# A change to a kernel

A Trainium2 kernel in Tile for eight cores. Each change is traced through the code before it is run; then its result is given, and at the end why.

## The inputs

From the reference program:

~~~python
D_MODEL = 1024
BATCH = 1
SEQ = 2048
DEPTH = 1
CHUNK = 64
CONV_A_GROUPS = 8
CONV_A_GROUP_DIM = D_MODEL // 16
CONV_A_DIM = CONV_A_GROUPS * CONV_A_GROUP_DIM
CONV_A_WIDTH = 3
DN_HEADS = 4
DN_HEAD_DIM = D_MODEL // 8
DN_DIM = DN_HEADS * DN_HEAD_DIM
DN_CONV_WIDTH = 4
MIX_DIM = CONV_A_DIM + DN_DIM
IN_PROJ_DIM = 3 * CONV_A_DIM + 4 * DN_DIM + 2 * DN_HEADS
N_GROUPS = 4
EXPERTS_PER_GROUP = 8
N_EXPERTS = N_GROUPS * EXPERTS_PER_GROUP
TOP_K = 2
EXPERT_FF = D_MODEL // 2
MOE_BLOCK = 128
EPS = 1e-6
kernel_name = "hybrid_conv_deltanet_hmoe_block"
_drawn_inputs = setup_float32
def setup_float32(seed: int = 0) -> dict:
    key = jax.random.key(0)
    ks = jax.random.split(key, 18)
    f32 = jnp.float32
    def normal(k, shape, scale):
        return jax.random.normal(k, shape, f32) * scale
    def gain(k, shape):
        return 1.0 + 0.05 * jax.random.normal(k, shape, f32)
    dt = jnp.exp(jax.random.uniform(ks[7], (DEPTH, DN_HEADS), f32, math.log(1e-3), math.log(1e-1)))
    return {
        "x": normal(ks[0], (BATCH, SEQ, D_MODEL), 1.0),
        "mix_norm_g": gain(ks[1], (DEPTH, D_MODEL)),
        "w_in": normal(ks[2], (DEPTH, D_MODEL, IN_PROJ_DIM), D_MODEL ** -0.5),
        "conv_a_w": normal(ks[3], (DEPTH, CONV_A_WIDTH, CONV_A_DIM), CONV_A_WIDTH ** -0.5),
        "conv_a_norm_g": gain(ks[4], (DEPTH, CONV_A_DIM)),
        "dn_conv_w": normal(ks[5], (DEPTH, DN_CONV_WIDTH, 3 * DN_DIM), DN_CONV_WIDTH ** -0.5),
        "dn_a_log": jnp.log(jax.random.uniform(ks[6], (DEPTH, DN_HEADS), f32, 1.0, 16.0)),
        "dn_dt_bias": dt + jnp.log(-jnp.expm1(-dt)),
        "dn_norm_g": gain(ks[8], (DEPTH, DN_HEAD_DIM)),
        "w_out": normal(ks[9], (DEPTH, MIX_DIM, D_MODEL), MIX_DIM ** -0.5),
        "ffn_norm_g": gain(ks[10], (DEPTH, D_MODEL)),
        "router_group_w": normal(ks[11], (DEPTH, D_MODEL, N_GROUPS), D_MODEL ** -0.5),
        "router_expert_w": normal(ks[12], (DEPTH, D_MODEL, N_EXPERTS), D_MODEL ** -0.5),
        "w_gate": normal(ks[13], (DEPTH, N_EXPERTS, D_MODEL, EXPERT_FF), D_MODEL ** -0.5),
        "w_up": normal(ks[14], (DEPTH, N_EXPERTS, D_MODEL, EXPERT_FF), D_MODEL ** -0.5),
        "w_down": normal(ks[15], (DEPTH, N_EXPERTS, EXPERT_FF, D_MODEL), EXPERT_FF ** -0.5),
        "final_norm_g": gain(ks[16], (D_MODEL,)),
    }
def setup_float32(seed=0):
    import zlib
    import numpy as np
    out = dict(_drawn_inputs(seed))
    spreads = {}
    factors = {}
    for name, (base, spread) in spreads.items():
        noise = np.random.default_rng([zlib.crc32(name.encode()), seed]).standard_normal(out[name].shape)
        drawn = base * np.exp(spread * noise) if base else spread * noise
        out[name] = __import__('jax').numpy.asarray(drawn.astype(out[name].dtype))
    for name, factor in factors.items():
        out[name] = (out[name] * factor).astype(out[name].dtype)
    return out
def setup_inputs():
    return {k: jnp.asarray(v).astype(jnp.bfloat16) for k, v in setup_float32(0).items()}
~~~

## The kernel

This version passes the check below. Parts that the changes do not touch are left out, as marked.

~~~python
import ml_dtypes
import numpy as np
import concourse.bass as bass
from concourse import mybir
from concourse.libnrt import ArmIdentity
from concourse.replica_groups import get_dma_mask_from_physical
from concourse.kernels.custom_comms.mesh import tile_mesh_allgather_device, tile_mesh_einops_device
F32 = mybir.dt.float32
BF = mybir.dt.bfloat16
I32 = mybir.dt.int32
U32 = mybir.dt.uint32
AF = mybir.ActivationFunctionType
OP = mybir.AluOpType
AX = mybir.AxisListType
GROUPS = [list(range(8))]
BIG = 1.0e30
EPS = 1e-6
def input_shard_spec():
    e = ("core_a", "core_b", "hbm")
    return {
        "w_gate": (None, e, None, None),
        "w_up": (None, e, None, None),
        "w_down": (None, e, None, None),
    }
ARMS = 128
PLACE = {ArmIdentity(k, n=ARMS).logical: ArmIdentity(k, n=ARMS).pa for k in range(ARMS)}
def _route(src, dst):
    return get_dma_mask_from_physical(PLACE[src].phys % ARMS, PLACE[dst].phys % ARMS)
# ... lines 29 to 52 left out
def kernel(tc, ins, outs):
    nc = tc.nc
    out = outs[0]
    V, S, T, G = nc.vector, nc.scalar, nc.tensor, nc.gpsimd
# ... lines 57 to 69 left out
    hall = [nc.dram_tensor(f"hall{w}", [1024, 1024], BF) for w in range(2)]
    part = [nc.dram_tensor(f"part{w}", [1024 + 128, 1024], BF) for w in range(2)]
    pid = nc.sync.partition_id()
    vpid = nc.vector.partition_id()
    def row128(ap):
        return ap.rearrange("(n p) -> n p", p=128)
    with (
        tc.sbuf_pool(name="keep", bufs=1) as keep,
        tc.psum_pool(name="ps", bufs=8) as psp,
    ):
        def ps(shape, dt=F32):
            return psp.tile(shape, dt, name="bank", tag="bank")
        onesb = keep.tile([128, 128], BF, name="onesb")
        V.memset(onesb[:], 1.0)
        identt = keep.tile([128, 131], BF, name="identt")
        G.dma_start(out=identt[:], in_=d_identb[:, :])
        identb = identt[:, 0:128]
        vecA = keep.tile([56, 128], BF, name="vecA")
# ... lines 88 to 90 left out
        xs = keep.tile([128, 2, 1024], BF, name="xs")
# ... lines 92 to 94 left out
        xh = keep.tile([3, 1024], BF, name="xh")
        nc.sync.dma_start(out=xh[:], in_=x[bass.ds((pid * 256 + 2045) % 2048, 3), :])
        core = keep.tile([128, 2], F32, name="core")
        nc.sync.dma_start(out=core[:], in_=d_core[bass.ds(pid, 1), :].to_broadcast([128, 2]))
        vecB = keep.tile([17, 128], BF, name="vecB")
# ... lines 100 to 102 left out
        eps_t = keep.tile([128, 4], F32, name="eps_t")
# ... lines 104 to 106 left out
        ones32 = keep.tile([128, 128], F32, name="ones32")
        V.memset(ones32[:], 1.0)
        sel = keep.tile([128, sel_np.shape[1]], F32, name="sel")
        ident = sel[:, 0:128]
        ucum = sel[:, 128:256]
        selb = keep.tile([128, selb_np.shape[1]], BF, name="selb")
# ... lines 113 to 117 left out
        small = keep.tile([128, small_np.shape[1]], F32, name="small")
        w_out = keep.tile([128, 8, 1024], BF, name="w_out", tag="wout")
        wr_b = keep.tile([128, 8, 36], BF, name="wr_b")
        gf8 = keep.tile([8, 128], BF, name="gf8")
        gfb = keep.tile([128, 1024], BF, name="gfb")
        gfin = keep.tile([128, 1024], BF, name="gfin")
        wmoe = {}
        def silu2(out, e, src):
            S.activation(e, src, AF.Tanh, scale=0.5)
            V.scalar_tensor_tensor(out, e, 1.0, src, OP.add, OP.mult)
        def behind(i, after, reason):
            if after is not None:
                tc.add_manual_dep(i.ins, after.ins.name, mybir.DependencyInfo(mybir.DependencyClass.Sync, mybir.DependencyReason.DATA), reason=reason)
        def load_moe(names, into=None, eng=nc.sync, after=None, **kw):
            for j, nm in enumerate(names):
                kind, m = nm[:2], int(nm[2])
                src = {"wg": "w_gate", "wu": "w_up", "wd": "w_down"}[kind]
                kt = 4 if kind == "wd" else 8
                if into is None:
                    wmoe[nm] = keep.tile([128, kt, 4096 // kt], BF, name=nm, **kw)[:]
                else:
                    wmoe[nm] = into[:, j * 4096:j * 4096 + 4096].rearrange("p (k f) -> p k f", k=kt)
                i = eng.dma_start(out=wmoe[nm], in_=ins[src][0, m].rearrange("(k p) f -> p k f", p=128))
                behind(i, after, "rows of the first wave go first")
        with tc.sbuf_pool(name="p1", bufs=1) as p1, tc.sbuf_pool(name="wk", bufs=2) as wk, tc.manual_schedule(engines={nc.scalar.engine, nc.tensor.engine, nc.sync.engine}):
            xq = p1.tile([96, 32], BF, name="xq")
            nc.sync.dma_start(out=xq[:], in_=x[bass.ds((pid * 256 + 2045) % 2048, 3), :].rearrange("r (p f) -> (r p) f", f=32))
            wba = p1.tile([128, 8, 8], BF, name="wba")
            nc.sync.dma_start(out=wba[:], in_=w_in[:, 3584:3592].rearrange("(k p) n -> p k n", p=128))
            adt = p1.tile([128, 2, 4], BF, name="adt")
# ... lines 148 to 151 left out
            zt = p1.tile([128, 1024], BF, name="zt")
            G.memset(zt[:], 0.0)
            wt = {}
            def load_w(g):
                wt[g] = keep.tile([128, 8, 512], BF, name="win", tag="win", bufs=3)
                nc.sync.dma_start(out=wt[g][:], in_=w_in[:, g * 512:(g + 1) * 512].rearrange("(k p) n -> p k n", p=128))
# ... lines 158 to 162 left out
            st = p1.tile([128, 4], F32, name="st")
            V.memset(st[:], 1.0)
            warm2 = ps([128, 512])
            junk = wk.tile([128, 1024], BF, name="junk", tag="rs")
            vT_ps = ps([128, 56], BF)
            T.transpose(vT_ps[:], vecA[:], identb[0:56, 0:56])
            vT = keep.tile([128, 56], F32, name="vT")
# ... lines 170 to 172 left out
            diagq = keep.tile([128, 4, 4, 128], BF, name="diagq", tag="x2")
            diagk = keep.tile([128, 4, 8, 128], BF, name="diagk", tag="t16")
            def diag(j, n):
                return diagq[:, j, n, :] if n < 4 else diagk[:, j, n - 4, :]
            def mk_diag(n, eng):
                for j in range(4):
                    eng.tensor_scalar(diag(j, n), identb, vT[:, 8 + j * 12 + n:9 + j * 12 + n], None, OP.mult)
            for n in (4, 5, 6, 7, 0, 1):
                mk_diag(n, G)
            hn = keep.tile([128, 2, 1024], BF, name="hn", tag="t8", bufs=1)
            hT = p1.tile([128, 8, 260], BF, name="hT")
            rh = p1.tile([128, 4], F32, name="rh")
            hmask = p1.tile([96, 3], F32, name="hmask")
# ... lines 186 to 190 left out
            jh = wk.tile([128, 1024], BF, name="jh", tag="oo")
            V.scalar_tensor_tensor(jh[:], xs[:, 1, :], 1.0, xs[:, 1, :], OP.mult, OP.mult, accum_out=st[:, 1:2])
            jq = p1.tile([96, 32], F32, name="jq")
# ... lines 194 to 213 left out
            hx = p1.tile([128, 8, 4], F32, name="hx")
            V.tensor_tensor(hx[:, :, 0:3], tph[:, :, 0:3], vT[:, 0:8].unsqueeze(2).to_broadcast([128, 8, 3]), OP.mult)
            V.scalar_tensor_tensor(hT[:, :, 0:3], hx[:, :, 0:3], core[:, 0:1], rh[:, 0:3].unsqueeze(1).to_broadcast([128, 8, 3]), OP.mult, OP.mult)
            def proj(g, m):
                pp = ps([128, 260])
                for k in range(8):
                    T.matmul(pp[:, 0:259], lhsT=wt[g][:, k, m * 128:(m + 1) * 128], rhs=hT[:, k, 0:259], start=(k == 0), stop=(k == 7))
                return pp
            qkv = p1.tile([128, 12, 256], BF, name="qkv")
            pjs = {}
            sqs = {}
            def conv_p(n):
                pjs[n] = proj(3 + n // 4, n % 4)
            def conv_cp(n):
                pp = pjs[n]
                pjs[n] = wk.tile([128, 260], BF, name="pj", bufs=4)
                S.copy(pjs[n][:, 0:259], pp[:, 0:259])
            def conv_a(n):
                conv_p(n)
                conv_cp(n)
            def conv_b(n):
                cp = ps([128, 256])
                for j in range(4):
                    T.matmul(cp[:], lhsT=diag(j, n), rhs=pjs[n][:, j:j + 256], start=(j == 0), stop=(j == 3))
                th = wk.tile([128, 260], F32, name="th", tag="th")[:, 0:256]
                silu2(qkv[:, n, :], th, cp[:])
                if n < 8:
                    sqs[n] = wk.tile([128, 256], BF, name="sq", bufs=4)
                    V.tensor_tensor(sqs[n][:], qkv[:, n, :], qkv[:, n, :], OP.mult)
            ssp = {}
            def conv_c(n):
                if n % 4 == 0:
                    ssp[n // 4] = ps([128, 2, 4])
                for t in range(2):
                    T.matmul(ssp[n // 4][:, t, n % 4:n % 4 + 1], lhsT=sqs[n][:, t * 128:(t + 1) * 128], rhs=onesb[:, 0:1], start=True, stop=True)
            sm = p1.tile([128, 24, 8], F32, name="sm")
            def col(i):
                return sm[:, i, :]
            def col3(i):
                return sm[:, i, :].rearrange("p (t h) -> p t h", t=2)
# ... lines 254 to 258 left out
            ea = p1.tile([128, 4], F32, name="ea")
# ... lines 260 to 292 left out
            conv_p(9)
            def zero_part(w):
                nc.sync.dma_start(out=part[w][0:1024, :].rearrange("(t p) d -> p t d", p=128), in_=zt[:].unsqueeze(1).to_broadcast([128, 8, 1024]))
            zero_part(0)
# ... lines 297 to 299 left out
            def split3(c):
                r3 = p1.tile([128, 3, 8], BF, name=f"r3_{c}")
                V.tensor_copy(r3[:, 0, :], col(c))
                V.tensor_tensor(col(tmp), col(c), r3[:, 0, :], OP.subtract)
                V.tensor_copy(r3[:, 1, :], col(tmp))
                V.tensor_tensor(r3[:, 2, :], col(tmp), r3[:, 1, :], OP.subtract)
                return r3
# ... lines 307 to 311 left out
            pxa = keep.tile([128, 4096], BF, name="pxa", tag="pxa")
            pxb = keep.tile([128, 4096], BF, name="pxb", tag="pxb")
            def sub(tl, lo, n):
                return tl[:, lo:lo + 8 * n].rearrange("p (u f) -> p u f", u=8)
            DT = sub(pxa, 3072, 128)
            D = sub(pxb, 0, 128)
# ... lines 318 to 320 left out
            kd = keep.tile([128, 8, 128], BF, name="kd", tag="t8", bufs=1)
            def bc(c, t):
                return sm[:, c, t * 4:t * 4 + 4].unsqueeze(2).to_broadcast([128, 4, 128])
            Ln_ = sub(pxa, 2048, 128)
            AT = p1.tile([128, 8, 128], BF, name="AT")
            qd = p1.tile([128, 8, 128], BF, name="qd")
            ee = p1.tile([128, 2, 4, 128], F32, name="ee", tag="t4")
# ... lines 328 to 354 left out
            def prep_k():
                S.activation(col(tmp2), col(tmp2), AF.Exp)
                V.tensor_tensor(col(skb), col(tmp2), col(beta), OP.mult)
                V.tensor_tensor(col(tmp), col(skd), col(R1c), OP.subtract)
                S.activation(col(egl), col(skd), AF.Exp)
                S.activation(col(skd), col(tmp), AF.Exp)
            def prep_kt(t):
                us = slice(t * 4, t * 4 + 4)
                kps = ps([128, 4, 128], BF)
                for h in range(4):
                    T.transpose(kps[:, h, :], qkv[:, 4 + h, t * 128:(t + 1) * 128], identb)
                V.tensor_tensor(vbk[:, us, 128:256], kps[:], bc(skb, t), OP.mult)
                V.tensor_tensor(kd[:, us, :], kps[:], bc(skd, t), OP.mult)
            def prep_v(t):
                us = slice(t * 4, t * 4 + 4)
                kps = ps([128, 4, 128], BF)
                for h in range(4):
                    T.transpose(kps[:, h, :], qkv[:, 8 + h, t * 128:(t + 1) * 128], identb)
                V.tensor_tensor(vbk[:, us, 0:128], kps[:], bc(hb, t), OP.mult)
            r2s = {}
            def prep_r_p(t):
                r2s[t] = ps([128, 4, 128])
                for h in range(4):
                    u = t * 4 + h
                    for j in range(3):
                        T.matmul(r2s[t][:, h, :], lhsT=R2s[0][:, j, u:u + 1].to_broadcast([128, 128]), rhs=identb, start=(j == 0), stop=(j == 2))
            def prep_r(t):
# ... lines 382 to 386 left out
                e2, e3 = ee[:, t], wk.tile([128, 4, 128], F32, name="e3", tag="oo")[:]
# ... lines 388 to 395 left out
            def prep_q(t):
                us = slice(t * 4, t * 4 + 4)
                tsl = slice(t * 128, (t + 1) * 128)
                qk = ps([128, 4, 128])
                for h in range(4):
                    T.matmul(qk[:, h, :], lhsT=qkv[:, 4 + h, tsl], rhs=qkv[:, h, tsl], start=True, stop=True)
                V.tensor_tensor(AT[:, us, :], qk[:], ee[:, t], OP.mult)
            z2 = p1.tile([128, 4, 256], BF, name="z2")
            def z_tile(m, pp=None):
                pp = pp or proj(6, m)
                th = wk.tile([128, 260], F32, name="th", tag="th")[:, 0:256]
                silu2(z2[:, m, :], th, pp[:, 3:259])
            fill = [lambda: z_tile(0), lambda: conv_b(8), lambda: conv_b(9), lambda: prep_kt(0), lambda: conv_b(10), lambda: prep_kt(1), lambda: conv_b(11),
                    lambda: prep_v(0), lambda: z_tile(1), lambda: prep_v(1), lambda: z_tile(2), lambda: z_tile(3)]
            def filler():
                if fill:
                    fill.pop(0)()
            prep_k()
            conv_cp(10)
            conv_cp(11)
            def halves(ap, s, odd):
                return ap.rearrange("p u (b o s) -> p u b o s", o=2, s=s)[:, :, :, 1 if odd else 0, :]
            for l in range(7):
                s = 1 << l
                if l:
                    Q = sub(pxb, 1024 + l % 3 * 1024, 128)
                    G.tensor_copy(Q, identb.unsqueeze(1).to_broadcast([128, 8, 128]))
                else:
                    Q = DT
                mask = halves(selb[:, 256 + l * 128:384 + l * 128].unsqueeze(1).to_broadcast([128, 4, 128]), s, True)
                iod = halves(identb.unsqueeze(1), s, True)[:, 0]
                for t in range(2):
                    us = slice(t * 4, t * 4 + 4)
                    pq = ps([128, 4, 64 // s, s])
                    for h in range(4):
                        u = t * 4 + h
                        T.matmul(pq[:, h], lhsT=Ln_[:, u, :], rhs=halves(DT[:, u:u + 1, :], s, True)[:, 0] if l else iod, start=True, stop=l > 0)
                        if not l:
                            T.matmul(pq[:, h], lhsT=identb, rhs=iod, start=False, stop=True)
                    V.tensor_tensor(halves(Q[:, us, :], s, True), pq[:], mask, OP.mult)
# ... lines 436 to 440 left out
                for t in range(2):
# ... lines 442 to 448 left out
                    if l < 6:
                        p3 = ps([128, 4, 64 // s, s])
                        for h in range(4):
                            u = t * 4 + h
                            T.matmul(p3[:, h], lhsT=Q[:, u, :], rhs=halves(D[:, u:u + 1, :], s, False)[:, 0], start=True, stop=True)
                        (S.copy if l else V.tensor_copy)(halves(D[:, us, :], s, False), p3[:])
                filler()
            while fill:
                filler()
            load_w(2)
            uw = p1.tile([128, 8, 256], BF, name="uw", tag="t4b")
            for u2 in (0, 2, 1, 3):
                pu = ps([128, 2, 256])
                for i in range(2):
                    u = u2 * 2 + i
                    T.matmul(pu[:, i, :], lhsT=DT[:, u, :], rhs=vbk[:, u, :], start=True, stop=True)
                S.copy(uw[:, u2 * 2:u2 * 2 + 2, :], pu[:])
            M0 = p1.tile([128, 4, 128], BF, name="M0")
            N0 = p1.tile([128, 4, 128], BF, name="N0")
            M1T = p1.tile([128, 4, 128], BF, name="M1T", tag="M1T")
# ... lines 469 to 481 left out
            mn = p1.tile([128, 4, 256], BF, name="mn", tag="yT")
            for h in range(4):
# ... lines 484 to 486 left out
                T.matmul(pm[:, 128:256], lhsT=kd[:, 4 + h, :], rhs=uw[:, 4 + h, 0:128], start=False, stop=True)
                (S.copy if h % 2 == 0 else V.tensor_copy)(mn[:, h, :], pm[:])
            mnall = keep.tile([128, 8, 1024], BF, name="mnall", tag="t16")
            tile_mesh_allgather_device(tc, mnall[:], mn[:].rearrange("p h f -> p (h f)"), "R p f -> S p R f", replica_groups=GROUPS)
            mnv = mnall[:].rearrange("p r (h f) -> p r h f", h=4)
            Sall = keep.tile([128, 8, 512], BF, name="Sall", tag="t8", bufs=1)
            V.memset(Sall[:, 0, :], 0.0)
            def s_step(r):
                psd = ps([128, 2, 128])
                psa = ps([128, 2, 128])
                for h in range(2, 4):
                    T.matmul(psa[:, h - 2, :], lhsT=identb, rhs=mnv[:, r, h, 128:256], start=True, stop=False)
                    T.matmul(psa[:, h - 2, :], lhsT=mnv[:, r, h, 0:128], rhs=Sall[:, r, h * 128:(h + 1) * 128], start=False, stop=True)
                for h in range(2):
                    T.matmul(psd[:, h, :], lhsT=mnv[:, r, h, 0:128], rhs=Sall[:, r, h * 128:(h + 1) * 128], start=True, stop=True)
                S.copy(Sall[:, r + 1, 256:512].rearrange("p (h f) -> p h f", h=2), psa[:])
                V.tensor_tensor(Sall[:, r + 1, 0:256].rearrange("p (h f) -> p h f", h=2), psd[:], mnv[:, r, 0:2, 128:256], OP.add)
# ... lines 504 to 515 left out
            vB = keep.tile([128, 17], F32, name="vB")
            V.tensor_copy(vB[:], vB_ps[:])
            yc = [p1.tile([128, 4, 128], F32, name=f"yc{t}") for t in range(2)]
            phs = {}
            def a_hc_p(m2, t, g):
                pp = ps([128, 2, 131])
                for i in range(2):
                    m = m2 * 2 + i
                    for k in range(8):
                        T.matmul(pp[:, i, :], lhsT=wt[g][:, k, m * 128:(m + 1) * 128], rhs=hT[:, k, t * 128:t * 128 + 131], start=(k == 0), stop=(k == 7))
                phs[m2, t, g] = pp
            def a_hc_v(m2, t):
                ac = wk.tile([128, 2, 131], F32, name="ac", tag="th")
                S.copy(ac[:], phs[m2, t, 2][:])
                ch = wk.tile([128, 2, 131], F32, name="ch", tag="th")
                pin(t, V.tensor_tensor(ch[:], phs[m2, t, 0][:], ac[:], OP.mult))
                for i in range(2):
                    m = m2 * 2 + i
                    if t:
                        S.activation(yc[t][:, m, :], ch[:, i, 1:129], AF.Copy, scale=vB[:, m:m + 1])
                    else:
                        V.tensor_scalar(yc[t][:, m, :], ch[:, i, 1:129], vB[:, m:m + 1], None, OP.mult)
                    for j in range(1, 3):
                        V.scalar_tensor_tensor(yc[t][:, m, :], ch[:, i, 1 + j:129 + j], vB[:, 4 * j + m:4 * j + m + 1], yc[t][:, m, :], OP.mult, OP.add)
            def a_hc(m2, t):
                a_hc_p(m2, t, 0)
                a_hc_p(m2, t, 2)
                a_hc_v(m2, t)
            def pin(t, ins):
                if t:
                    tc.keep_in_program_order(ins)
            pbs = {}
            def a_b_p(t):
                pbs[t] = ps([128, 4, 128])
                for m in range(4):
                    for k in range(8):
                        T.matmul(pbs[t][:, m, :], lhsT=wt[1][:, k, m * 128:(m + 1) * 128], rhs=hT[:, k, 3 + t * 128:131 + t * 128], start=(k == 0), stop=(k == 7))
            def a_b_v(t):
                V.tensor_tensor(yc[t][:], yc[t][:], pbs[t][:], OP.mult)
            def a_b(t):
                a_b_p(t)
                a_b_v(t)
            def rstd_bc(src, n, lhs):
                sq = wk.tile([128, 4, 128], BF, name="sqn")
                S.activation(sq[:], src, AF.Square)
                pv = ps([128, 4, 128])
                T.matmul(pv[:], lhsT=lhs, rhs=sq[:], start=True, stop=True)
                def rest():
                    rs = wk.tile([128, 4, 128], F32, name="rs", tag="rs")
                    S.activation(rs[:], pv[:], AF.Ln, scale=1.0 / n, bias=eps_t[:, 0:1])
                    S.activation(rs[:], rs[:], AF.Exp, scale=-0.5)
                    return rs
                return rest
            def a_norm(t):
                rs = rstd_bc(yc[t][:], 64.0, blkb)()
                for m in range(4):
                    V.scalar_tensor_tensor(yT[:, m, t * 128:t * 128 + 128], yc[t][:, m, :], vB[:, 12 + m:13 + m], rs[:, m, :], OP.mult, OP.mult)
            yT = p1.tile([128, 8, 256], BF, name="yT", tag="yT")
            def lnq_cols():
                S.activation(col3(lnq), ssp[0][:], AF.Ln, bias=eps_t[:, 1:2])
                V.scalar_tensor_tensor(col(R2c), col(lnq), -0.5, col(Gc), OP.mult, OP.add)
                V.tensor_scalar(col(R2c), col(R2c), float(np.log(128.0 ** -0.5)), None, OP.add)
                return split3(R2c)
            BT = p1.tile([128, 2, 4, 128], BF, name="BT")
            Sin = p1.tile([128, 4, 128], BF, name="Sin")
            b1 = p1.tile([128, 4, 128], BF, name="b1", tag="M1T")
            hg = p1.tile([128, 1], F32, name="hg")
            V.tensor_scalar(hg[:], vB[:, 16:17], 0.5, None, OP.mult)
            def map_q(t):
                pb = ps([128, 4, 128])
                for h in range(4):
                    T.matmul(pb[:, h, :], lhsT=uw[:, t * 4 + h, 128:256], rhs=AT[:, t * 4 + h, :], start=True, stop=True)
                V.tensor_tensor(b1[:] if t else BT[:, 0], qd[:, t * 4:t * 4 + 4, :], pb[:], OP.subtract)
            def map_q2():
                pc = ps([128, 4, 128])
                for h in range(4):
                    T.matmul(pc[:, h, :], lhsT=M0[:, h, :], rhs=b1[:, h, :], start=True, stop=True)
                S.copy(BT[:, 1], pc[:])
            pos = {}
            def heads(t):
                pos[t] = ps([128, 4, 128])
                for h in range(4):
                    T.matmul(pos[t][:, h, :], lhsT=uw[:, t * 4 + h, 0:128], rhs=AT[:, t * 4 + h, :], start=True, stop=False)
                    if t:
                        T.matmul(pos[t][:, h, :], lhsT=N0[:, h, :], rhs=b1[:, h, :], start=False, stop=False)
                    T.matmul(pos[t][:, h, :], lhsT=Sin[:, h, :], rhs=BT[:, t, h, :], start=False, stop=True)
            def heads_out(t, rs):
                oo = wk.tile([128, 4, 128], F32, name="oo", tag="oo")
                V.scalar_tensor_tensor(oo[:], pos[t][:], hg[:, 0:1], rs[:], OP.mult, OP.mult)
                V.tensor_tensor(yT[:, 4:8, t * 128:t * 128 + 128], oo[:], z2[:, :, t * 128:t * 128 + 128], OP.mult)
            x2 = keep.tile([128, 2, 1024], F32, name="x2", tag="x2")
            xo = {}
            def out_proj(t, nh, ks):
                fresh = (t, nh) not in xo
                if fresh:
                    xo[t, nh] = ps([128, 512])
                for k in ks:
                    T.matmul(xo[t, nh][:], lhsT=yT[:, k, t * 128:(t + 1) * 128], rhs=w_out[:, k, nh * 512:(nh + 1) * 512], start=(fresh and k == ks[0]), stop=(not fresh and k == ks[-1]))
                if not fresh:
                    V.tensor_tensor(x2[:, t, nh * 512:(nh + 1) * 512], xo[t, nh][:], xs[:, t, nh * 512:(nh + 1) * 512], OP.add)
            st2 = keep.tile([128, 2], F32, name="st2")
            gfT = keep.tile([128, 8], F32, name="gfT")
            wr = keep.tile([128, 8, 36], F32, name="wr")
            lg = keep.tile([128, 2, 40], F32, name="lg")
            metaA = [keep.tile([128, 8, 4], F32, name=f"metaA{w}") for w in range(2)]
            def route_w():
                gps2 = ps([128, 128], BF)
                T.transpose(gps2[:, 0:8], gf8[:], identb[0:8, 0:8])
                V.tensor_copy(gfT[:], gps2[:, 0:8])
                V.tensor_tensor(wr[:], wr_b[:], gfT[:].unsqueeze(2).to_broadcast([128, 8, 36]), OP.mult)
                V.memset(lg[:], -BIG)
            def route(t, xT, junk2, pool):
                for kh in range(2):
                    tp = ps([128, 4, 128])
                    for k in range(4):
                        T.transpose(tp[:, k, :], x2[:, t, (kh * 4 + k) * 128:(kh * 4 + k + 1) * 128], ident)
                    if kh == 0:
                        V.tensor_copy(xT[:, kh * 4:kh * 4 + 4, :], tp[:])
                    else:
                        S.copy(xT[:, kh * 4:kh * 4 + 4, :], tp[:])
                S.activation(junk2, x2[:, t, :], AF.Square, accum_out=st2[:, t:t + 1])
                S.activation(st2[:, t:t + 1], st2[:, t:t + 1], AF.Ln, scale=1.0 / 1024, bias=eps_t[:, 0:1])
                S.activation(st2[:, t:t + 1], st2[:, t:t + 1], AF.Exp, scale=-0.5)
                yield
                pl = ps([128, 36])
                for k in range(8):
                    T.matmul(pl[:], lhsT=xT[:, k, :], rhs=wr[:, k, :], start=(k == 0), stop=(k == 7))
                V.tensor_scalar(lg[:, t, 0:4], pl[:, 0:4], st2[:, t:t + 1], None, OP.mult)
                V.tensor_scalar(lg[:, t, 8:40], pl[:, 4:36], st2[:, t:t + 1], None, OP.mult)
                meta = pool.tile([128, 4], F32, name="meta", bufs=1)
                m8 = pool.tile([128, 8], F32, name="m8", bufs=1)
                i8 = pool.tile([128, 8], U32, name="i8", bufs=1)
                sc = pool.tile([128, 8], F32, name="sc", bufs=1)
                V.max(m8[:], lg[:, t, 0:8])
                V.max_index(i8[:], m8[:], lg[:, t, 0:8])
                V.tensor_copy(sc[:, 0:1], i8[:, 0:1])
                V.tensor_scalar(sc[:, 1:2], m8[:, 0:1], -1.0, None, OP.mult)
                eg = pool.tile([128, 4], F32, name="eg", bufs=1)
                S.activation(eg[:], lg[:, t, 0:4], AF.Exp, bias=sc[:, 1:2], accum_out=sc[:, 2:3])
                ml = pool.tile([128, 32], F32, name="ml", bufs=1)
                V.tensor_scalar(ml[:], small[:, 48:80], sc[:, 0:1], -BIG, OP.not_equal, OP.mult)
                V.tensor_tensor(ml[:], ml[:], lg[:, t, 8:40], OP.add)
                v8 = pool.tile([128, 8], F32, name="v8", bufs=1)
                j8 = pool.tile([128, 8], U32, name="j8", bufs=1)
                V.max(v8[:], ml[:])
                V.max_index(j8[:], v8[:], ml[:])
                V.tensor_tensor(sc[:, 4:5], v8[:, 1:2], v8[:, 0:1], OP.subtract)
                yield
                S.activation(sc[:, 5:6], sc[:, 4:5], AF.Exp)
                V.tensor_copy(meta[:, 0:2], j8[:, 0:2])
                V.tensor_scalar(sc[:, 6:7], sc[:, 5:6], 1.0, sc[:, 2:3], OP.add, OP.mult)
                V.reciprocal(meta[:, 2:3], sc[:, 6:7])
                V.tensor_tensor(meta[:, 3:4], meta[:, 2:3], sc[:, 5:6], OP.mult)
                tile_mesh_einops_device(tc, metaA[t][:], meta[:], repeat="R p f -> S p R f", replica_groups=GROUPS, stream="meta")
                yield
            def send(t):
                h2 = xs[:, t, :]
                tc.keep_in_program_order(V.scalar_tensor_tensor(h2, x2[:, t, :], st2[:, t:t + 1], gfb[:], OP.mult, OP.mult))
                tile_mesh_einops_device(tc, hall[t][:, :].rearrange("(r p) d -> p r d", r=8), h2, repeat="R p d -> S p R d", replica_groups=GROUPS, stream="h")
            npass = keep.tile([1, 2], I32, name="npass")
            rows = keep.tile([1, 2], I32, name="rows")
            first = {}
            def slots(w, pool):
                mv = metaA[w][:].rearrange("p r f -> p f r")
                le = pool.tile([128, 2, 8], F32, name="le", bufs=1)
                first[w] = V.tensor_scalar(le[:], mv[:, 0:2, :], core[:, 1:2], None, OP.subtract)
                eq = pool.tile([128, 2, 4, 8], F32, name="eq", **({"tag": "sq", "bufs": 4} if pool is wk else {"bufs": 1}))
# ... lines 683 to 685 left out
                msk = pool.tile([128, 32], BF, name="msk", bufs=1)
# ... lines 687 to 690 left out
                tot = pool.tile([128, 2, 32], F32, name="tot", **({"tag": "sq", "bufs": 4} if pool is wk else {"bufs": 1}))
                V.tensor_copy(tot[:].rearrange("p a f -> p (a f)"), pr[:])
                inc = pool.tile([128, 32], F32, name="inc", bufs=1)
                V.tensor_tensor_scan(inc[:], small[:, 0:32], tot[:, 1, :], 0.0, OP.mult, OP.add)
                rk = pool.tile([128, 32], F32, name="rk", bufs=1)
                V.tensor_tensor(rk[:], inc[:], tot[:, 1, :], OP.subtract)
                V.tensor_tensor(rk[:], rk[:], tot[:, 0, :], OP.add)
                rsel = pool.tile([128, 2, 32], F32, name="rsel", **({"tag": "sq", "bufs": 4} if pool is wk else {"bufs": 1}))
                V.tensor_tensor(rsel[:], eqf, rk[:].unsqueeze(1).to_broadcast([128, 2, 32]), OP.mult)
                rc = keep.tile([128, 2, 8], F32, name=f"rc{w}")
                V.tensor_reduce(rc[:], rsel[:].rearrange("p c (m r) -> p c r m", m=4), AX.X, OP.add)
                ghi = pool.tile([128, 2, 8], BF, name="ghi", bufs=1)
                V.tensor_copy(ghi[:], mv[:, 2:4, :])
                glo = pool.tile([128, 2, 8], F32, name="glo", bufs=1)
                V.tensor_tensor(glo[:], mv[:, 2:4, :], ghi[:], OP.subtract)
                rv = keep.tile([128, 16, 4, 4], BF, name=f"rv{w}")
# ... lines 707 to 709 left out
                used = pool.tile([1, 4], F32, name="used", bufs=1)
                V.tensor_scalar(used[:], inc[0:1].rearrange("p (m r) -> p m r", r=8)[:, :, 7], 128.0, -1.0, OP.min, OP.add)
                V.tensor_scalar(used[:], used[:], 0.0, None, OP.max)
                usei = pool.tile([1, 4], I32, name="usei", bufs=1)
# ... lines 714 to 718 left out
                cmx = pool.tile([128, 1], F32, name="cmx", bufs=1)
                V.tensor_reduce(cmx[:], inc[:].rearrange("p (m r) -> p m r", r=8)[:, :, 7], AX.X, OP.max)
                over = pool.tile([128, 7], F32, name="over", bufs=1)
                V.tensor_scalar(over[:], small[:, 33:40], cmx[:, 0:1], None, OP.is_lt)
                ovs = pool.tile([128, 1], F32, name="ovs", bufs=1)
                V.tensor_reduce(ovs[:], over[:], AX.X, OP.add)
                V.tensor_copy(npass[:, w:w + 1], ovs[0:1, :])
                return rc, rv
            def table(rc, rv, ob, pool, sfx=""):
                for i in range(16):
# ... lines 729 to 732 left out
                sl = pool.tile([128, 4, 4], F32, name="sl" + sfx, bufs=1)
                V.tensor_copy(sl[:], pi[:])
                id1 = pool.tile([128, 4], F32, name="id1" + sfx, bufs=1)
                V.scalar_tensor_tensor(id1[:], sl[:, 0, :], -1.0, sl[:, 1, :], OP.add, OP.add)
                gidx = (pool if sfx == "x" else keep).tile([128, 4], I32, name="gidx" + sfx)
                V.tensor_scalar(gidx[:], id1[:], 0.0, None, OP.max)
                emp = pool.tile([128, 4], F32, name="emp" + sfx, bufs=1)
                V.tensor_scalar(emp[:], id1[:], 0.0, small[:, 80:81], OP.is_lt, OP.mult)
                sidx = (pool if sfx == "x" else keep).tile([128, 4], I32, name="sidx" + sfx)
                V.tensor_tensor(sidx[:], id1[:], emp[:], OP.add)
                gat = (pool if sfx == "x" else keep).tile([128, 4], F32, name="gat" + sfx)
                V.tensor_tensor(gat[:], sl[:, 2, :], sl[:, 3, :], OP.add)
                V.tensor_scalar(gat[:], gat[:], 0.5, None, OP.mult)
                return gidx, sidx, gat
            last = {}
            def gather(w, m, gidx, X):
                last[w] = G.indirect_dma_start(out=X, out_offset=None, in_=hall[w][:, :], in_offset=bass.IndirectOffsetOnAxis(ap=gidx[:, m:m + 1].bitcast(U32), axis=0))
                return X
            for i in range(6):
                if i < 4:
# ... lines 753 to 778 left out
            late = keep.tile([128, 8192], BF, name="late", tag="t16")
            load_moe(["wu2", "wd2"], into=late)
            scr = keep.tile([128, 4096], BF, name="scr", tag="pxb")
            xT0 = scr[:, 0:2048].bitcast(F32).rearrange("p (k f) -> p k f", k=8)
            ob0 = scr[:, 2048:4096].rearrange("p (i f) -> p i f", i=16)
            junk0 = wk.tile([128, 1024], BF, name="junk0", tag="rs")
            rt = route(0, xT0, junk0[:], wk)
            next(rt)
            prep_r_p(1)
            next(rt)
            next(rt)
            send(0)
            a_hc_p(1, 1, 0)
# ... lines 792 to 804 left out
            X0 = keep.tile([128, 4, 1024], BF, name="X0", tag="t8", bufs=1)
            Xs = {(0, m): gather(0, m, tab[0][0], X0[:, m, :]) for m in range(4)}
            heads_out(1, rs1)
            for nh in range(2):
# ... lines 809 to 817 left out
            zero_part(1)
        with tc.sbuf_pool(name="p2", bufs=1) as p2, tc.sbuf_pool(name="w2", bufs=2) as w2, tc.manual_schedule(engines={nc.scalar.engine, nc.tensor.engine, nc.gpsimd.engine}):
            shapes = {(w, m): T.shape_register(w * 4 + m) for w in range(2) for m in range(4)}
            zrow = p2.tile([1, 128], BF, name="zrow")
            G.memset(zrow[:], 0.0)
            def load_shapes(w):
                n = nc.values_load(rows[0:1, w:w + 1], engines=(nc.tensor.engine,), min_val=0, max_val=2 ** 31 - 1)
                T.move_shape([shapes[w, m] for m in range(4)], [[(1, ((n >> (7 * m)) & 127) + 1)] for m in range(4)])
            def gate_up(w, m, X, shape=None):
                def live(ap):
                    return ap if shape is None else ap.shape_from_register(shape)
                XT = w2.tile([128, 8, 128], BF, name="XT")
                for kh in range(2):
                    tp = ps([128, 4, 128], BF)
                    for k in range(4):
                        T.transpose(tp[:, k, :], X[:, (kh * 4 + k) * 128:(kh * 4 + k + 1) * 128], identb)
                    (V.tensor_copy if kh else S.copy)(XT[:, kh * 4:kh * 4 + 4, :], tp[:])
                pg = ps([128, 4, 128])
                pu = ps([128, 4, 128])
                if shape is not None:
                    for pp in (pg, pu):
                        T.matmul(pp[:], lhsT=zrow[:], rhs=zrow[:].unsqueeze(1).to_broadcast([1, 4, 128]), start=True, stop=True)
                for wn, pp in ((f"wg{m}", pg), (f"wu{m}", pu)):
                    for f in range(4):
                        for k in range(8):
                            T.matmul(live(pp[:, f, :]), lhsT=wmoe[wn][:, k, f * 128:(f + 1) * 128], rhs=live(XT[:, k, :]), start=(k == 0), stop=(k == 7))
                th = w2.tile([128, 4, 128], F32, name="th2")
                S.activation(th[:], pg[:], AF.Tanh, scale=0.5)
                V.scalar_tensor_tensor(th[:], th[:], 1.0, pg[:], OP.add, OP.mult)
                act = w2.tile([128, 4, 128], BF, name="act", bufs=3)
                V.tensor_tensor(act[:], th[:], pu[:], OP.mult)
                return act
            def down(w, m, act, sidx, gat):
                y = w2.tile([128, 1024], BF, name="y", bufs=4)
                for nh in range(2):
                    py = ps([128, 512])
                    for f in range(4):
                        T.matmul(py[:], lhsT=act[:, f, :], rhs=wmoe[f"wd{m}"][:, f, nh * 512:(nh + 1) * 512], start=(f == 0), stop=(f == 3))
                    if nh == 0:
                        S.activation(y[:, 0:512], py[:], AF.Copy, scale=gat[:, m:m + 1])
                    else:
                        V.tensor_scalar(y[:, 512:1024], py[:], gat[:, m:m + 1], None, OP.mult)
                G.indirect_dma_start(out=part[w][:, :], out_offset=bass.IndirectOffsetOnAxis(ap=sidx[:, m:m + 1].bitcast(U32), axis=0), in_=y[:], in_offset=None, compute_op=OP.add)
            def overflow(w, rc, rv):
                n = nc.values_load(npass[0:1, w:w + 1], min_val=0, max_val=7)
                with tc.If(n > 0):
                    with tc.For_i(0, n, 1):
                        V.tensor_scalar(rc[:], rc[:], -128.0, None, OP.add)
                        gi, si, ga = table(rc, rv, w2.tile([128, 16, 128], BF, name="ob", tag="ob"), w2, "x")
                        with tc.For_i(0, 4, 1) as m:
                            wgu = keep.tile([128, 2, 8, 512], BF, name="wgu", tag="wout")
                            buf = p2.tile([128, 8192], BF, name="buf", tag="finA")
                            wd = buf[:, 0:4096].rearrange("p (k f) -> p k f", k=4)
                            X = buf[:, 4096:5120]
                            XT = buf[:, 5120:6144].rearrange("p (k f) -> p k f", k=8)
                            act = buf[:, 6144:6656]
                            actT = buf[:, 6656:7168].rearrange("p (k f) -> p k f", k=4)
                            y = buf[:, 7168:8192]
                            for j, (dst, src) in enumerate(((wgu[:, 0], "w_gate"), (wgu[:, 1], "w_up"), (wd, "w_down"))):
                                nc.sync.dma_start(out=dst, in_=ins[src][0, bass.ds(m, 1)].rearrange("e (k p) f -> p (e k) f", p=128))
                            cix = w2.tile([128, 2], I32, name="cix")
                            cga = w2.tile([128, 1], F32, name="cga")
                            V.tensor_copy(cix[:, 0:1], gi[:, bass.ds(m, 1)])
                            V.tensor_copy(cix[:, 1:2], si[:, bass.ds(m, 1)])
                            V.tensor_copy(cga[:], ga[:, bass.ds(m, 1)])
                            G.indirect_dma_start(out=X, out_offset=None, in_=hall[w][:, :], in_offset=bass.IndirectOffsetOnAxis(ap=cix[:, 0:1].bitcast(U32), axis=0))
                            tp = ps([128, 8, 128], BF)
                            for k in range(8):
                                T.transpose(tp[:, k, :], X[:, k * 128:(k + 1) * 128], identb)
                            V.tensor_copy(XT, tp[:])
                            pp = [ps([128, 512]), ps([128, 512])]
                            for j in range(2):
                                for k in range(8):
                                    T.matmul(pp[j][:], lhsT=XT[:, k, :], rhs=wgu[:, j, k, :], start=(k == 0), stop=(k == 7))
                            th = X.bitcast(F32)
                            S.activation(th, pp[0][:], AF.Tanh, scale=0.5)
                            V.scalar_tensor_tensor(th, th, 1.0, pp[0][:], OP.add, OP.mult)
                            V.tensor_tensor(act, th, pp[1][:], OP.mult)
                            tq = ps([128, 4, 128], BF)
                            for f in range(4):
                                T.transpose(tq[:, f, :], act[:, f * 128:(f + 1) * 128], identb)
                            V.tensor_copy(actT, tq[:])
                            for nh in range(2):
                                py = ps([128, 512])
                                for f in range(4):
                                    T.matmul(py[:], lhsT=actT[:, f, :], rhs=wd[:, f, nh * 512:(nh + 1) * 512], start=(f == 0), stop=(f == 3))
                                V.tensor_scalar(y[:, nh * 512:(nh + 1) * 512], py[:], cga[:, 0:1], None, OP.mult)
                            G.indirect_dma_start(out=part[w][:, :], out_offset=bass.IndirectOffsetOnAxis(ap=cix[:, 1:2].bitcast(U32), axis=0), in_=y, in_offset=None, compute_op=OP.add)
            def warm(n):
                pw = ps([128, 512])
                for i in range(n):
                    T.matmul(pw[:], lhsT=onesb[:], rhs=onesb[:].unsqueeze(1).to_broadcast([128, 4, 128]), start=True, stop=True)
            rcvs = {}
            def combine(w):
                rcvs[w] = keep.tile([128, 2, 8, 512], BF, name="rcv", tag=("wout", "t16")[w])
                rcv = rcvs[w]
                with tc.collective(replica_groups=GROUPS, shared_outs=[rcv[:, nh] for nh in range(2)], sems=2, stream=f"a2a{w}") as cc:
                    incs = [cc.remote_dma_broadcast_einops(rcv[:, nh], part[w][0:1024, nh * 512:(nh + 1) * 512], remote_sem=cc.sems[nh], rearrange="R (S p) d -> S p R d", sizes={"p": 128}) for nh in range(2)]
                    for nh in range(2):
                        cc.wait_inc(cc.sems[nh], incs[nh], acquire=[rcv[:, nh]])
            st3 = p2.tile([128, 4], F32, name="st3")
            def final(t):
                rcv = rcvs[t]
                tc.keep_in_program_order(S.preload_act_table_set("natural_log_exp_and_others"))
                for nh in range(2):
# ... lines 923 to 926 left out
                    junk3 = w2.tile([128, 512], BF, name="junk3", tag="ob")
# ... lines 928 to 931 left out
                fin = w2.tile([128, 2, 512], BF, name="fin", tag="fin")
                if t == 0:
                    finA = p2.tile([128, 2, 8, 512], BF, name="finA", tag="finA")
                    dst = [finA[:, nh] for nh in range(2)]
                else:
                    dst = [keep.tile([128, 8, 512], BF, name="finB", tag="win", bufs=3)[:] for nh in range(2)]
                for nh in range(2):
                    V.scalar_tensor_tensor(fin[:, nh], x2[:, t, nh * 512:(nh + 1) * 512], st3[:, 2:3], gfin[:, nh * 512:(nh + 1) * 512], OP.mult, OP.mult)
                with tc.collective(replica_groups=GROUPS, shared_outs=dst, sems=2, stream=f"f{t}") as cc:
                    for arm in tc.SwitchCoreId([mybir.EngineType.Pool], n=ARMS):
                        me = arm.logical % 8
                        root = arm.logical - me
                        if me:
                            to = PLACE[root]
                            for nh in range(2):
                                cc.remote_dma(dst[nh][:, me, :], fin[:, nh], remote_sem=cc.sems[nh], pid=to.pnc, routing_id=to.rid, dma_engine_mask=_route(arm.logical, root))
                        else:
                            cc.wait_entry_barrier(synchronizes=dst)
                            for nh in range(2):
# ... lines 951 to 957 left out
            xT1 = w2.tile([128, 8, 128], F32, name="xT", tag="ob")
            junk1 = w2.tile([128, 1024], BF, name="junk2", tag="fin")
            acts = {}
            rt = route(1, xT1, junk1[:], w2)
            next(rt)
            acts[0, 0] = gate_up(0, 0, Xs[0, 0], shapes[0, 0])
            next(rt)
            next(rt)
            send(1)
            acts[0, 1] = gate_up(0, 1, Xs[0, 1], shapes[0, 1])
            seq = [(w, m) for w in range(2) for m in range(4)]
            for i in range(8):
                w, m = seq[i]
                if i > 0 and i + 1 < 8:
                    acts[seq[i + 1]] = gate_up(*seq[i + 1], Xs[seq[i + 1]], shapes[seq[i + 1]])
                if i == 1:
                    rcv1 = slots(1, w2)
                if i == 2:
                    tab.append(table(*rcv1, w2.tile([128, 16, 128], BF, name="ob", tag="ob"), w2, "1"))
                    for j in range(4):
                        Xs[1, j] = gather(1, j, tab[1][0], w2.tile([128, 1024], BF, name="X", bufs=4)[:])
# ... lines 979 to 989 left out
~~~

## The check

Each version is built for the chip and then run in the instruction-level simulator with its race detector on. The run must end, and the outputs must be finite and agree with the reference within bounds. A version can fail by a data race, a semaphore race, a deadlock, NaN or inf, wrong values, a read of memory that it has not written, or a refusal by the build. The simulator fills memory that was never written with NaN and refuses most reads of bytes that still belong to an earlier tile. Tile gives a tile its slot at its first write; tiles of one tag take their slots in the order in which the code first writes them, while other ready work may be reordered; a deadlock over slots is found when the kernel is built.

## Change 1, to the kernel above

~~~diff
--- before.py
+++ after.py
@@ -633,6 +633,7 @@
                         V.tensor_copy(xT[:, kh * 4:kh * 4 + 4, :], tp[:])
                     else:
                         S.copy(xT[:, kh * 4:kh * 4 + 4, :], tp[:])
+                yield
                 S.activation(junk2, x2[:, t, :], AF.Square, accum_out=st2[:, t:t + 1])
                 S.activation(st2[:, t:t + 1], st2[:, t:t + 1], AF.Ln, scale=1.0 / 1024, bias=eps_t[:, 0:1])
                 S.activation(st2[:, t:t + 1], st2[:, t:t + 1], AF.Exp, scale=-0.5)
@@ -778,11 +779,13 @@
                 out_proj(0, nh, range(4, 8))
             late = keep.tile([128, 8192], BF, name="late", tag="t16")
             load_moe(["wu2", "wd2"], into=late)
+            zero_part(1)
             scr = keep.tile([128, 4096], BF, name="scr", tag="pxb")
             xT0 = scr[:, 0:2048].bitcast(F32).rearrange("p (k f) -> p k f", k=8)
             ob0 = scr[:, 2048:4096].rearrange("p (i f) -> p i f", i=16)
             junk0 = wk.tile([128, 1024], BF, name="junk0", tag="rs")
             rt = route(0, xT0, junk0[:], wk)
+            next(rt)
             next(rt)
             prep_r_p(1)
             next(rt)
@@ -815,7 +818,6 @@
                 out_proj(1, nh, range(4))
             load_moe(["wg2"], after=last[0], tag="pxb")
             load_moe(["wg3", "wu3", "wd3"], after=last[0], tag="win", bufs=3)
-            zero_part(1)
         with tc.sbuf_pool(name="p2", bufs=1) as p2, tc.sbuf_pool(name="w2", bufs=2) as w2, tc.manual_schedule(engines={nc.scalar.engine, nc.tensor.engine, nc.gpsimd.engine}):
             shapes = {(w, m): T.shape_register(w * 4 + m) for w in range(2) for m in range(4)}
             zrow = p2.tile([1, 128], BF, name="zrow")
@@ -823,18 +825,24 @@
             def load_shapes(w):
                 n = nc.values_load(rows[0:1, w:w + 1], engines=(nc.tensor.engine,), min_val=0, max_val=2 ** 31 - 1)
                 T.move_shape([shapes[w, m] for m in range(4)], [[(1, ((n >> (7 * m)) & 127) + 1)] for m in range(4)])
-            def gate_up(w, m, X, shape=None):
-                def live(ap):
-                    return ap if shape is None else ap.shape_from_register(shape)
+            gbank = [ps([128, 4, 128]) for _ in range(4)]
+            XTs = {}
+            def gate_up_t(w, m, X):
                 XT = w2.tile([128, 8, 128], BF, name="XT")
                 for kh in range(2):
                     tp = ps([128, 4, 128], BF)
                     for k in range(4):
                         T.transpose(tp[:, k, :], X[:, (kh * 4 + k) * 128:(kh * 4 + k + 1) * 128], identb)
                     (V.tensor_copy if kh else S.copy)(XT[:, kh * 4:kh * 4 + 4, :], tp[:])
-                pg = ps([128, 4, 128])
-                pu = ps([128, 4, 128])
-                if shape is not None:
+                XTs[w, m] = XT
+            def gate_up(w, m, X, shape):
+                def live(ap):
+                    return ap.shape_from_register(shape)
+                if (w, m) not in XTs:
+                    gate_up_t(w, m, X)
+                XT = XTs[w, m]
+                pg, pu = gbank[m % 2 * 2:m % 2 * 2 + 2]
+                if (w, m) in ((0, 0), (0, 1)):
                     for pp in (pg, pu):
                         T.matmul(pp[:], lhsT=zrow[:], rhs=zrow[:].unsqueeze(1).to_broadcast([1, 4, 128]), start=True, stop=True)
                 for wn, pp in ((f"wg{m}", pg), (f"wu{m}", pu)):
@@ -881,11 +889,12 @@
                             V.tensor_copy(cix[:, 1:2], si[:, bass.ds(m, 1)])
                             V.tensor_copy(cga[:], ga[:, bass.ds(m, 1)])
                             G.indirect_dma_start(out=X, out_offset=None, in_=hall[w][:, :], in_offset=bass.IndirectOffsetOnAxis(ap=cix[:, 0:1].bitcast(U32), axis=0))
-                            tp = ps([128, 8, 128], BF)
+                            bk = [ps([128, 512]) for _ in range(3)]
+                            tp = bk[0][:].bitcast(BF).rearrange("p (k f) -> p k f", k=8)
                             for k in range(8):
                                 T.transpose(tp[:, k, :], X[:, k * 128:(k + 1) * 128], identb)
-                            V.tensor_copy(XT, tp[:])
-                            pp = [ps([128, 512]), ps([128, 512])]
+                            V.tensor_copy(XT, tp)
+                            pp = bk[1:]
                             for j in range(2):
                                 for k in range(8):
                                     T.matmul(pp[j][:], lhsT=XT[:, k, :], rhs=wgu[:, j, k, :], start=(k == 0), stop=(k == 7))
@@ -893,12 +902,12 @@
                             S.activation(th, pp[0][:], AF.Tanh, scale=0.5)
                             V.scalar_tensor_tensor(th, th, 1.0, pp[0][:], OP.add, OP.mult)
                             V.tensor_tensor(act, th, pp[1][:], OP.mult)
-                            tq = ps([128, 4, 128], BF)
+                            tq = tp[:, 0:4, :]
                             for f in range(4):
                                 T.transpose(tq[:, f, :], act[:, f * 128:(f + 1) * 128], identb)
-                            V.tensor_copy(actT, tq[:])
+                            V.tensor_copy(actT, tq)
                             for nh in range(2):
-                                py = ps([128, 512])
+                                py = bk[1 + nh]
                                 for f in range(4):
                                     T.matmul(py[:], lhsT=actT[:, f, :], rhs=wd[:, f, nh * 512:(nh + 1) * 512], start=(f == 0), stop=(f == 3))
                                 V.tensor_scalar(y[:, nh * 512:(nh + 1) * 512], py[:], cga[:, 0:1], None, OP.mult)
@@ -960,8 +969,11 @@
             acts = {}
             rt = route(1, xT1, junk1[:], w2)
             next(rt)
+            gate_up_t(0, 0, Xs[0, 0])
+            next(rt)
+            next(rt)
             acts[0, 0] = gate_up(0, 0, Xs[0, 0], shapes[0, 0])
-            next(rt)
+            gate_up_t(0, 1, Xs[0, 1])
             next(rt)
             send(1)
             acts[0, 1] = gate_up(0, 1, Xs[0, 1], shapes[0, 1])
~~~

### Trace

**Step 1. The hunks in order.**
- `route`: a `yield` is added between the `xT` copies and the `Square`, making four yields instead of three.
- End of p1: `zero_part(1)` moves from after the last `load_moe` to just after the `late` loads (sync queue, `zt`, `part[1]`). One more `next(rt)` follows the first for `route(0)`.
- `gate_up` is split. `gate_up_t` writes `XT` (w2, 2 slots) into `XTs`. `pg`/`pu` become pairs of `gbank`, four PSUM tiles of tag "bank" (8 slots). The zero matmul runs only for (0,0) and (0,1).
- `overflow`: `tp`, `pp`, `tq`, `py` become views or members of three tiles `bk`.
- p2 driver: `gate_up_t(0,0)`, two `next`, `gate_up(0,0)`, `gate_up_t(0,1)`, `next`, `send(1)`, `gate_up(0,1)`.

**Step 2. Are both generators advanced far enough?**
Segments are now: (a) transposes and copies, (b) `st2`, (c) logits to `sc[:, 4:5]`, (d) gates and the `metaA` exchange.

Before, `route(0)` ran ab, `prep_r_p(1)`, c, d. Now it runs a, b, `prep_r_p(1)`, c, d, which is the same instruction order.

`route(1)` runs a; transposes of (0,0); b; c; `gate_up(0,0)`; transposes of (0,1); d; `send(1)`. That is four `next` calls for four yields. `send(1)` reads `st2[:, 1:2]`, which b wrote, and it follows d as before. No segment is dropped and no `StopIteration` arises.

**Step 3. Does moving `zero_part(1)` lose an order?**
Its source `zt` is filled by `G.memset(zt[:], 0.0)` early in p1 and printed lines never rewrite it. Its target is `part[1][0:1024]`. The other printed accesses of `part[1]` are `down(1, m)`, `overflow(1, ...)` and `combine(1)`, all later in the code, so the zero write still precedes the accumulations and Tile orders dependent accesses of the tensor.

Sync is manually scheduled in p1, so this DMA issues after `load_moe(["wu2", "wd2"], into=late)`. That load waits for tag `t16`, held by `mnall`, whose readers come earlier and need nothing from `part[1]`. Formerly the DMA stood behind loads tied to `last[0]`; now it waits for less. No cycle appears.

**Step 4. Does every `gate_up` call find its `XT`?**
The calls are (0,0), (0,1), then `seq[i + 1]` for i = 1 to 6, that is (0,2) through (1,3). The first two have entries in `XTs`; the others meet `if (w, m) not in XTs` and make one. All printed calls pass four arguments, matching the now mandatory `shape`.

Slots: (0,0) takes one, (0,1) the other. (0,2) reuses the first after the matmuls of (0,0), issued long before. (0,1)'s transposes are written while (0,0)'s XT may still be read, but they have the second slot. There is no wait on a later instruction.

**Step 5. What lies in the columns a short matmul does not write?**
Take counts 70 for (0,0), 90 for (0,1), 50 for (0,2). In (0,0) the zero matmul writes all 512 columns of banks 0 and 1 of `gbank`; the live matmuls then write columns 0–69 of each 128-column block. (0,1) does the same on banks 2 and 3. For (0,2), `m % 2 * 2` is 0, so banks 0 and 1 return without zeroing: columns 0–49 are new, 50–69 hold (0,0)'s results, 70–127 are zero. (1,3) uses banks 2 and 3 with older results of (0,1), (0,3) and (1,1).

Can the stale columns reach an output? Column j becomes row j of `y` in `down`, multiplied by `gat[:, m:m + 1]`. An empty slot has zero in `sl`, so `gat` is 0 and `id1` is -1; `emp` then adds `small[:, 80:81]` to its scatter index. The constant is left out, but this index path is untouched. The stale values are finite, so the product is zero. `used` gives count − 1, clipped to 0..127, and `move_shape` adds 1, so every filled slot is computed. Values therefore hold.

**Step 6. Do the accumulation bits survive reuse?**
Each block f runs k = 0..7 to the end before f + 1 starts. PSUM bits: the Trainium skill's PSUM page says `first_mm` clears bits over the whole bank but leaves data. So block 1's start clears block 0's bits after block 0 is complete, and columns past the live count keep their data. Nothing later adds to a finished block. For (0,2), k = 0 starts with `start=True`, so old sums are overwritten in the live columns.

**Step 7. Is reuse of a `gbank` pair ordered with its readers?**
The readers are `S.activation(th[:], pg[:])`, `V.scalar_tensor_tensor(..., pg[:], ...)` and `V.tensor_tensor(act[:], th[:], pu[:])`. The next writer, (w, m+2), writes the same tile objects, so Tile emits the write-after-read waits; a new slot is not involved. The two pairs are separate banks, so matmuls of m + 1 beside Vector reads of m meet no bank conflict.

**Step 8. Can the bank tag run out?**
Slots are taken at first write, so the four `gbank` tiles occupy none until `gate_up(0,0)` and `gate_up(0,1)`. Afterwards four of eight remain. `gate_up_t` needs two `tp`, released by a Scalar and a Vector copy; `down` two `py`, likewise released; `route` at most two `tp`, then `pl`. `warm` is one unread tile. None of these holds a bank while awaiting a further one.

`overflow` needs three `bk` plus one table tile released by `V.tensor_copy(sl[:], pi[:])`: 4 + 3 + 1 = 8 even if the last were still held. Parts of `slots`, `table`, `final` and the loop tail are left out and are not judged.

At the p1 boundary, the four `xo` banks are freed by `V.tensor_tensor(x2...)`, which `route(1)` itself depends on. No circular wait is visible.

**Step 9. Are the `overflow` views legal and ordered?**
`bk[0]` is 512 fp32, or 2048 bytes; as bf16 it is 1024 elements, exactly 8 × 128. Transposes write bf16 from bf16 into even, aligned runs, which suits the pairwise writes the PSUM page warns about. `tq` overwrites blocks 0–3 after `V.tensor_copy(XT, tp)` has read them; `py = bk[1 + nh]` overwrites `pp` after the tanh and both Vector reads, with `start=(f == 0)`. These are same-tile dependencies. `tp` and `tq` are already APs, so dropping `[:]` changes nothing.

**Step 10. Do the manual queues form a cycle?**
Tensor: transposes of (0,0) need `X0`, gathered after `send(0)` in p1. `pl` then needs `xT1`, copied in segment a. Scalar: the copy for (0,0) precedes `Square`, needing only those transposes. `gate_up(0,0)`'s tanh precedes segment d's `Exp`, and the gate matmuls need weights, `XT` and a loaded shape, not `metaA[1]`. The line calling `load_shapes(0)` is left out; its values come from the first wave. The queues advance.

**Step 11. Weighing.**
No fault was found. The riskiest new access is the read of un-rezeroed `gbank` columns from (0,2) on; `T.matmul(pp[:], lhsT=zrow[:], ...)` on both pairs makes them finite and the zero `gat` scale cancels them. The remaining doubt is the bank count in the omitted lines. The forecast is a pass.

Verdict before the run: it passes the check (chance of passing: 87 in 100).

### Result

The version passed the check.

## Why change 1 passed

A near version deadlocked:

~~~text
concourse.bass_interp.DeadlockException: Deadlock detected!
Tile bank_2518 (needed by I-2487, BassTileConditionalBlock from kernel.py::871) is waiting for a slot of tag 'bank' (without tag= or offset=, a tile's tag is its name) of pool 'ps' (bufs=8); only 4 of that tag's slots are held (by bank_1838, bank_1839, bank_1840, bank_1841), but this control-flow block can't start until as many are free as its body uses.
If the tiles on a line above must be live at the same time, raise bufs= for their tag or give some of them another tag.
[cut]
~~~

From that version to this one:

~~~diff
--- before.py
+++ after.py
@@ -890,9 +890,10 @@
                             V.tensor_copy(cga[:], ga[:, bass.ds(m, 1)])
                             G.indirect_dma_start(out=X, out_offset=None, in_=hall[w][:, :], in_offset=bass.IndirectOffsetOnAxis(ap=cix[:, 0:1].bitcast(U32), axis=0))
-                            tp = ps([128, 8, 128], BF)
+                            bk = [ps([128, 512]) for _ in range(3)]
+                            tp = bk[0][:].bitcast(BF).rearrange("p (k f) -> p k f", k=8)
                             for k in range(8):
                                 T.transpose(tp[:, k, :], X[:, k * 128:(k + 1) * 128], identb)
-                            V.tensor_copy(XT, tp[:])
-                            pp = [ps([128, 512]), ps([128, 512])]
+                            V.tensor_copy(XT, tp)
+                            pp = bk[1:]
                             for j in range(2):
                                 for k in range(8):
@@ -902,10 +903,10 @@
                             V.scalar_tensor_tensor(th, th, 1.0, pp[0][:], OP.add, OP.mult)
                             V.tensor_tensor(act, th, pp[1][:], OP.mult)
-                            tq = ps([128, 4, 128], BF)
+                            tq = tp[:, 0:4, :]
                             for f in range(4):
                                 T.transpose(tq[:, f, :], act[:, f * 128:(f + 1) * 128], identb)
-                            V.tensor_copy(actT, tq[:])
+                            V.tensor_copy(actT, tq)
                             for nh in range(2):
-                                py = ps([128, 512])
+                                py = bk[1 + nh]
                                 for f in range(4):
                                     T.matmul(py[:], lhsT=actT[:, f, :], rhs=wd[:, f, nh * 512:(nh + 1) * 512], start=(f == 0), stop=(f == 3))
~~~

The tightest place is the PSUM tag "bank" with `bufs=8`. `gbank = [ps([128, 4, 128]) for _ in range(4)]` now keeps four slots across the expert calls, so `overflow` has four left.

The message gives the rule: the control-flow block cannot start until as many slots are free as its body uses. Four slots were held, by bank_1838 to bank_1841, likely the `gbank` tiles. The near version's body named six bank tiles: `tp`, two `pp`, `tq`, and a `py` in each of two trips. `table` adds `pi`, whose allocation is left out; one tile makes seven. How the builder counts a body is not printed, but the message shows that the count exceeded four, so it likely counts these tiles rather than their peak of live ones.

Now `bk = [ps([128, 512]) for _ in range(3)]` serves all six roles through `tq = tp[:, 0:4, :]`, `pp = bk[1:]` and `py = bk[1 + nh]`. With one `pi` that is 3 + 1 = 4, exactly what is free. In the kernel before the change no `gbank` was held, so seven fitted in eight.

Reuse keeps values right because each overwritten view has been read: `XT` is copied before `tq`, and `act` is computed before `py` starts with `start=(f == 0)`.

On a chip. No chip run of this version is shown, and a pass in the simulator leaves that open.

The trace in hindsight. The forecast was right. Step 8 decided it: 4 `gbank` + 3 `bk` + 1 table tile = 8 of 8. It did not state that a control-flow block needs all its slots free before it starts, but its sum, with every tile held together, covers that rule. Two sentences are inexact, without bearing on the forecast. In Step 7 the next writer of a pair is (w, m+2) only for m = 0 and 1; after (0,2) and (0,3) it is (1,0) and (1,1), on the same tiles. In Step 8 `route(1)` reads only `x2[:, 1, :]`, so it depends on the release of the two `xo` banks of t = 1; `route(0)` depends on the two of t = 0. Steps 5 and 8 rested on left-out lines of `table`, and Step 10 on the unseen `load_shapes(0)` call. The pass settles the doubt about the bank count for this build, and shows that the unzeroed `gbank` columns gave no wrong values with these inputs. It does not show that the `overflow` body was executed; that needs an expert with more rows than one pass holds.

To carry over. When a change keeps PSUM tiles of a shared tag live across a control-flow block, add the held slots to every tile of that tag that the block's body names, called helpers included, and compare the sum with `bufs`.
